# A change to a kernel

A Trainium2 kernel in raw Bass. Each change is traced through the code before it is run; then its result is given, and at the end why.

## The inputs

From the reference program:

~~~python
D_MODEL = 2048
BATCH = 1
SEQ = 512
DEPTH = 1
ATTN_WIDTH = D_MODEL // 2
ATTN_HEAD_DIM = 128
ATTN_HEADS = ATTN_WIDTH // ATTN_HEAD_DIM
DILATED_PATTERNS = ((128, 1), (512, 4), (2048, 16))
ROPE_THETA = 500000.0
ROPE_DIM = ATTN_HEAD_DIM // 4
GLA_VALUE_WIDTH = D_MODEL - ATTN_WIDTH
GLA_KEY_WIDTH = GLA_VALUE_WIDTH // 2
GLA_HEADS = 4
GLA_DK = GLA_KEY_WIDTH // GLA_HEADS
GLA_DV = GLA_VALUE_WIDTH // GLA_HEADS
GLA_GATE_RANK = 16
GLA_GATE_NORMALIZER = 16.0
GLA_CHUNK = 64
IN_SPLITS = (ATTN_WIDTH, ATTN_WIDTH, ATTN_WIDTH,
             GLA_KEY_WIDTH, GLA_KEY_WIDTH, GLA_VALUE_WIDTH, GLA_VALUE_WIDTH,
             GLA_GATE_RANK, GLA_GATE_RANK)
IN_WIDTH = sum(IN_SPLITS)
D_FF = 5632
CONV_WIDTH = 3
EPS = 1e-6
kernel_name = "hymba_gla_dilated_attn_convglu_encoder"
_drawn_inputs = setup_inputs
def setup_inputs(seed: int = 0) -> dict:
    key = jax.random.key(seed)
    ks = jax.random.split(key, 20)
    nrm = lambda k, shape, scale: jax.random.normal(k, shape, jnp.float32) * scale
    gain = lambda k, shape: 1.0 + 0.02 * jax.random.normal(k, shape, jnp.float32)
    L = DEPTH
    return {
        "x": jax.random.normal(ks[0], (BATCH, SEQ, D_MODEL), jnp.float32),
        "norm1_g": gain(ks[1], (L, D_MODEL)),
        "w_in": nrm(ks[2], (L, D_MODEL, IN_WIDTH), D_MODEL ** -0.5),
        "gf_up": nrm(ks[3], (L, GLA_GATE_RANK, GLA_KEY_WIDTH), GLA_GATE_RANK ** -0.5),
        "gf_b": nrm(ks[4], (L, GLA_KEY_WIDTH), 0.1),
        "gb_up": nrm(ks[5], (L, GLA_GATE_RANK, GLA_KEY_WIDTH), GLA_GATE_RANK ** -0.5),
        "gb_b": nrm(ks[6], (L, GLA_KEY_WIDTH), 0.1),
        "gla_norm_g": gain(ks[7], (L, GLA_DV)),
        "attn_norm_g": gain(ks[8], (L, ATTN_WIDTH)),
        "w_out": nrm(ks[9], (L, D_MODEL, D_MODEL), D_MODEL ** -0.5),
        "norm2_g": gain(ks[10], (L, D_MODEL)),
        "w_gate": nrm(ks[11], (L, D_MODEL, D_FF), D_MODEL ** -0.5),
        "w_up": nrm(ks[12], (L, D_MODEL, D_FF), D_MODEL ** -0.5),
        "conv_w": nrm(ks[13], (L, CONV_WIDTH, D_FF), CONV_WIDTH ** -0.5),
        "conv_b": nrm(ks[14], (L, D_FF), 0.02),
        "w_down": nrm(ks[15], (L, D_FF, D_MODEL), D_FF ** -0.5),
        "final_norm_g": gain(ks[16], (D_MODEL,)),
    }
def setup_inputs(seed=0):
    import zlib
    import numpy as np
    out = dict(_drawn_inputs(seed))
    spreads = {}
    factors = {'gf_b': 5.427,
     'gb_b': 5.282,
     'gla_norm_g': 7.73,
     'attn_norm_g': 5.004,
     'norm2_g': 4.596,
     'conv_b': 6.678,
     'final_norm_g': 2.912}
    for name, (base, spread) in spreads.items():
        noise = np.random.default_rng([zlib.crc32(name.encode()), seed]).standard_normal(out[name].shape)
        drawn = base * np.exp(spread * noise) if base else spread * noise
        out[name] = __import__('jax').numpy.asarray(drawn.astype(out[name].dtype))
    for name, factor in factors.items():
        out[name] = (out[name] * factor).astype(out[name].dtype)
    return out
~~~

## The kernel

This version passes the check below. Parts that the changes do not touch are left out, as marked.

~~~python
from contextlib import ExitStack
import concourse.bass as bass
import numpy as np
from concourse import mybir
F32 = mybir.dt.float32
F32R = mybir.dt.float32r
I32 = mybir.dt.int32
ALU = mybir.AluOpType
ACT = mybir.ActivationFunctionType
AX_X = mybir.AxisListType.X
P = 128
S = 512
D = 2048
ST = S // P
KT = D // P
EPS = 1e-6
AW = 1024
AH = 8
HD = AW // AH
ROPE = HD // 4
# ... lines 21 to 23 left out
GH = 4
# ... lines 25 to 27 left out
DV = GV // GH
RANK = 16
CH = 64
NC = S // CH
GSCALE = float(DK) ** -0.5
F = 5632
FT = F // P
G = 4
# ... lines 36 to 42 left out
BLK = 512
KS = 2
SLAB = KS * BLK
NSL = KT // KS
IN_BLOCKS = [("gq", OFF_GQ, "f"), ("gk", OFF_GK, "f"), ("gr0", OFF_GR, "f"), ("gr1", OFF_GR + BLK, "f"),
# ... lines 48 to 50 left out
Z_SLABS = 2
Z_COL = IN_W - P
Z_KS = KT // Z_SLABS
IN0 = Z_SLABS
WG0 = IN0 + NSL * len(IN_BLOCKS)
HALF = NSL // 2
WA0 = WG0 + HALF * (D // BLK)
# ... lines 58 to 60 left out
START = {name: IN0 + NSL * b for b, (name, _, _) in enumerate(IN_BLOCKS)}
def side_pieces():
    side = {}
    def put(n, piece, arg):
        side.setdefault(n, []).append((piece, arg))
# ... lines 66 to 91 stand in the diff
G_N1, G_N2, G_AN, G_GN = 0, KT, 2 * KT, 2 * KT + AH
PCOLS = NROWS + 4 * FT
# ... lines 94 to 99 stand in the diff
    sums, masks = [], []
# ... lines 101 to 114 left out
    half = ROPE // 2
# ... lines 116 to 121 left out
    return floats, toep.astype(np.float32), rope.astype(np.float32), np.concatenate(masks, axis=1)
def encoder_block(nc, x, norm1_g, w_in, gf_up, gf_b, gb_up, gb_b, gla_norm_g, attn_norm_g, w_out,
# ... lines 124 to 127 left out
        return nc.alloc_sbuf_tensor_at(name, shape, dt, offset=offset)
    def sb(name, shape, dt=F32):
# ... lines 130 to 133 left out
    with ctx:
        def sem(name):
            return ctx.enter_context(nc.semaphore(name))
        xT_hi = sb("xT_hi", [P, KT, S], F32R)
        xT_lo = sb("xT_lo", [P, KT, S], F32R)
# ... lines 139 to 141 left out
        tab = sb("tab", [P, 7 * P])
        ident = tab[:, 0:P]
        sums = [tab[:, P * (1 + i):P * (2 + i)] for i in range(6)]
        seen = sb("seen", [P, 2 * P], I32)
        ones = sb("ones", [P, P])
        small = sb("small", [P, 2 * S])
        zrope = sb("zrope", [P, S])
        par = sb("par", [P, PCOLS])
        stat = sb("stat", [P, 64])
# ... lines 151 to 154 left out
        def ar(name, kb, shape, dt=F32):
            return at(name, arena + int(kb * KB), shape, dt)
        xin = [ar(f"xin{s}", 8 * s, [P, D]) for s in range(ST)]
        junk = ar("junk", 64, [P, D])
        prow = ar("prow", 32, [P, 5, P])
# ... lines 160 to 163 left out
        qT = [ar("qT0", 48, [P, 4, S]), ar("qT1", 8, [P, 4, S])]
        kT = [ar("kT0", 56, [P, 4, S]), ar("kT1", 16, [P, 4, S])]
# ... lines 166 to 171 left out
        gg = ar("gg", 86, [P, ST, P])
        gt = ar("gt", 88, [P, S])
        o_acc = ar("o_acc", 90, [P, 2, S])
# ... lines 175 to 195 stand in the diff
        w_in_sem = [sem(f"w_landed{i}") for i in range(RING)]
# ... lines 197 to 200 left out
        hid_added = sem("hid_added")
        act_chain = sem("act_chain")
        dve_chain = sem("dve_chain")
        pool_init = sem("pool_init")
        pool_chain = sem("pool_chain")
        par_t = sem("par_t")
        par_done = sem("par_done")
        ssq_done = sem("ssq_done")
        inv_done = sem("inv_done")
        rstd_done = sem("rstd_done")
        xn_done = sem("xn_done")
        turned = sem("turned")
        xhi_done = sem("xhi_done")
        x_ready = sem("x_ready")
        gate_pre = sem("gate_pre")
        l_done = sem("l_done")
        g_done = sem("g_done")
# ... lines 218 to 225 left out
        kv_used = sem("kv_used")
        o_done = sem("o_done")
        o_saved = sem("o_saved")
        osq_done = sem("osq_done")
        osum_done = sem("osum_done")
        oinv_done = sem("oinv_done")
        orstd_done = sem("orstd_done")
        go_done = sem("go_done")
        in_act = sem("in_act")
        rope_done = sem("rope_done")
        score_done = sem("score_done")
# ... lines 237 to 239 left out
        p_turned = sem("p_turned")
# ... lines 241 to 250 stand in the diff
        conv2 = sem("conv2")
# ... lines 252 to 255 left out
        fsq_done = sem("fsq_done")
        fin_done = sem("fin_done")
        stored = sem("stored")
# ... lines 259 to 266 left out
        out_t = out.rearrange("b (s p) n -> p (b s) n", p=P)
# ... lines 268 to 278 left out
        ORDER = [("gate", i) for i in range(NSL)] + [("down", i) for i in range(2 * (D // BLK))] \
            + [("up", i) for i in range(NSL)]
        FIRST = [w for w in ORDER if w[0] != "down"]
# ... lines 282 to 307 left out
        def _(sp):
# ... lines 309 to 318 left out
            for i, (what, k) in enumerate(FIRST):
                load(FF0 + i, ffn_slab(what, k, 0))
            with sp.Fori(1, NG) as g:
                for i, (what, k) in enumerate(ORDER):
# ... lines 323 to 350 stand in the diff
            pool.dma_start(prow[0:FT, 4, :], conv_b.rearrange("l (r c) -> (l r) c", c=P)).then_inc(tab_in, 16)
            pool.wait_ge(xn_done, ST)
            for i in range(2):
                pool.memset(at_m[i][:, :, :], 0.0).then_inc(pool_init, 1)
                pool.wait_ge(pool_init, 6 + i)
# ... lines 356 to 377 stand in the diff
        @block.tensor
        def _(pe):
# ... lines 380 to 384 left out
            def slab(n0, wait, kind, banks, k0, first, last, free=None, inputs=(xT_hi, xT_lo)):
# ... lines 386 to 388 left out
                for m in range(4):
# ... lines 390 to 392 left out
                    for k in range(KS):
# ... lines 394 to 398 left out
                        mm = three(banks[m][:, :], wh, wl, a, al, first and k == 0, last and k == KS - 1, kind == "f")
                    if m == 3:
# ... lines 401 to 412 stand in the diff
                for s in range(ST):
                    mm = pe.transpose(B[k % 4][:, s * P:(s + 1) * P], src(s), ident)
# ... lines 415 to 438 stand in the diff
            def keys(hd):
                pe.wait_ge(keys_done, hd + 1)
                for t in range(ST):
                    mm = pe.transpose(B[0][:, t * P:(t + 1) * P], e[3][:, t * P:(t + 1) * P], ident)
# ... lines 443 to 447 left out
            def states(hd, part):
# ... lines 449 to 463 left out
                mm.then_inc(kv_done, 1)
            def gla_out(hd):
# ... lines 466 to 471 stand in the diff
                        pe.matmul(B[v][:, c], gv[:, t, h * DV + v * P:h * DV + (v + 1) * P],
# ... lines 473 to 478 left out
            def gla_norm(h):
# ... lines 480 to 483 left out
                for v in range(2):
                    mm = pe.matmul(B[3][:, :], ones[:, :], osq[:, v, :], start=(v == 0), stop=(v == 1))
# ... lines 486 to 499 stand in the diff
                pe.wait_ge(p_done, h + 1)
# ... lines 501 to 504 left out
            def pv(h):
                b, hh = divmod(h, 4)
                pe.wait_ge(pt_act, 2 * h + 2)
                pe.wait_ge(pt_dve, 2 * h + 2)
                if hh == 0:
                    pe.wait_ge(in_act, 1 + 4 * (9 if b == 0 else 12))
                for j in range(ST):
# ... lines 512 to 523 stand in the diff
                    hi, lo = ksplit(w_hi[n][:, :], P), ksplit(w_lo[n][:, :], P)
# ... lines 525 to 535 stand in the diff
                else:
                    b, i = divmod(n - WG0, HALF)
                    k0 = KS * i + (0 if n < WA0 else KT // 2)
                    pe.wait_ge(x_ready, KT + k0 + KS)
                    def out_free(m):
                        if b == 0:
                            pe.wait_ge(in_act, IN_BANKS - 3 + m)
                        else:
                            pe.wait_ge(hid_added, 4 * (b - 1) + m + 1)
                    slab(n, n, "t", A, k0, i == 0, i == HALF - 1, out_free)
# ... lines 546 to 554 stand in the diff
                    n = n0 + i + step * g
                    if what == "down":
                        j, half = divmod(k, 2)
                        if k == 0:
                            pe.wait_ge(alo_done, G * g)
                        def free(m):
# ... lines 561 to 566 left out
                            else:
                                pe.wait_ge(hid_added, added + 4 * (j - 2) + m + 1)
                        slab(n0 + i, n, "t", B if j % 2 == 0 else A, half * KS, half == 0, half == 1, free,
                             (act_hi, act_lo))
# ... lines 571 to 576 stand in the diff
                            else:
                                pe.wait_ge(conv2, G * (g - 1) + m + 1)
                                pe.wait_ge(hid_added, added - 4 + m + 1)
# ... lines 580 to 592 left out
        def _(act):
            chain = [0]
            def link(ins):
                chain[0] += 1
                ins.then_inc(act_chain, 1)
                act.wait_ge(act_chain, chain[0])
            def split(n0, wait, g8):
                slot = n0 % RING
                act.wait_ge(w_in_sem[slot], 16 * (n0 // RING + 1) + 16 * g8)
# ... lines 602 to 609 stand in the diff
                    act.wait_ge(ssq_done, s)
                act.activation(junk[:, :], xin[s][:, :], ACT.Square, accum_out=stat[:, SSQ + s:SSQ + s + 1])\
# ... lines 612 to 626 stand in the diff
                    act.activation(zrope[96:P, :], A[0][96:P, :], ACT.Copy).then_inc(in_act, 1)
# ... lines 628 to 656 left out
            def gate(hd):
                act.wait_ge(gate_pre, hd + 1)
                if hd:
# ... lines 660 to 666 stand in the diff
                act.wait_ge(decay_done, hd + 1)
# ... lines 668 to 696 left out
            def ptrans(h):
                for j in (0, 2):
                    act.wait_ge(p_turned, 4 * h + j + 1)
# ... lines 700 to 721 stand in the diff
                        pieces[piece](arg)
                if n >= WA0 and (n - WA0) % HALF == HALF - 1:
                    j = (n - WA0) // HALF
                    for s in range(ST):
                        act.wait_ge(hid_added, OUT_BANKS // 2 + 4 * j + s + 1)
                        act.activation(sqj[:, :], hid[j][:, s, :], ACT.Square,
                                       accum_out=stat[:, SS2 + 4 * s + j:SS2 + 4 * s + j + 1]).then_inc(ssq_done, 1)
# ... lines 729 to 741 stand in the diff
# ... lines 742 to 760 left out
            for j in range(4):
                for s in range(ST):
                    act.wait_ge(hid_added, OUT_BANKS + DOWN_BANKS * (NG - 1) + 4 * j + s + 1)
                    act.activation(sqj[:, :], hid[j][:, s, :], ACT.Square,
                                   accum_out=stat[:, SS2 + 4 * s + j:SS2 + 4 * s + j + 1]).then_inc(fsq_done, 1)
# ... lines 766 to 771 stand in the diff
            def link(ins):
                chain[0] += 1
                ins.then_inc(dve_chain, 1)
                dve.wait_ge(dve_chain, chain[0])
            def split(n0, wait):
                slot = n0 % RING
                dve.wait_ge(hi_done, wait + 1)
                dve.tensor_tensor(w_lo[slot][:, :], raw[slot][:, :], w_hi[slot][:, :].bitcast(F32), ALU.subtract)\
                    .then_inc(lo_done, 1)
# ... lines 781 to 788 stand in the diff
            for s in range(ST):
                dve.tensor_scalar(xin[s][:, :], xin[s][:, :], stat[:, RSTD + s:RSTD + s + 1], None, ALU.mult)\
                    .then_inc(xn_done, 1)
            def tile_lo(k, g0, seq):
                dve.wait_ge(xhi_done, seq + 1)
# ... lines 794 to 820 stand in the diff
                dve.wait_ge(exp_done, hd + 1)
                dve.wait_ge(in_act, 1 + 8)
# ... lines 823 to 862 left out
            def gla_norm(h):
# ... lines 864 to 868 left out
                for v in range(2):
# ... lines 870 to 872 left out
                    ins = dve.tensor_tensor(go[:, 2 * h + v, :], go[:, 2 * h + v, :], o_acc[:, v, :], ALU.mult)
                ins.then_inc(go_done, 1)
# ... lines 875 to 882 stand in the diff
                                                   accum_out=stat[:, MX + t:MX + t + 1])
                link(ins)
# ... lines 885 to 892 left out
            def ptrans(h):
                for j in (1, 3):
                    dve.wait_ge(p_turned, 4 * h + j + 1)
                    dve.tensor_copy(probT[:, j, :], B[j][:, :]).then_inc(pt_dve, 1)
            def gla_cat(i):
                for c in (2 * i, 2 * i + 1):
# ... lines 899 to 926 stand in the diff
                b, i = divmod(n - WG0, HALF)
                if n >= WG0 and i == HALF - 1:
# ... lines 929 to 931 left out
                    for s in range(ST):
                        if s == 3:
                            dve.wait_ge(slab_done, n + 1)
# ... lines 935 to 943 stand in the diff
                link(dve.tensor_reduce(stat[:, RSTD:RSTD + ST], ss, AX_X, ALU.add))
                inverse(stat[:, RSTD:RSTD + ST], stat[:, RSTD:RSTD + ST], D, inv_done)
# ... lines 946 to 967 stand in the diff
                    if what == "gate" and k == 0:
                        src = par[:, NROWS:].rearrange("p (q f) -> p q f", f=FT)[:, :, bass.ds(g * G, G)]
                        if step:
                            dve.wait_ge(conv2, G * g)
# ... lines 972 to 977 stand in the diff
                            dve.wait_ge(conv1, G * g + m + 1)
                            dve.scalar_tensor_tensor(out=cv[:, m, 1:S], in0=A[m][:, 0:S - 1],
# ... lines 980 to 1012 left out
# ... lines 1013 to 1025 stand in the diff
    import concourse.bacc as bacc
# ... lines 1027 to 1036 left out
~~~

## The check

Each version is built for the chip and then run in the instruction-level simulator with its race detector on. The run must end, and the outputs must be finite and agree with the reference within bounds. A version can fail by a data race, a semaphore race, a deadlock, NaN or inf, wrong values, a read of memory that it has not written, or a refusal by the build. The simulator fills memory that was never written with NaN and refuses most reads of bytes that still belong to an earlier tile.

## Change 1, to the kernel above

~~~diff
--- before.py
+++ after.py
@@ -66,26 +66,24 @@
     first = START["gv0"] + 4
     for hd in range(2 * GH):
         n = first + 4 * hd
-        put(n, "gate", hd)
-        put(n + 1, "decay", hd)
-        put(n + 2, "keys", hd)
-        put(n + 4, "states_a", hd)
-        put(n + 4, "states_b", hd)
-        put(n + 5, "gla_out", hd)
+        for k, piece in enumerate(("gate", "decay", "keys", "states_a", "states_b", "gla_out")):
+            put(n + k, piece, hd)
         if hd % 2:
             put(n + 6, "gla_norm", hd // 2)
-    for h in range(AH // 2):
-        n = START["aq1"] + 6 * h
+    for b in range(2):
+        for i, name in enumerate((f"aq{b}", f"ak{b}")):
+            for m in range(4):
+                put(START[name] + NSL + m, "rotate", (b, i, m))
+    for h in range(AH):
+        n = START["aq1"] + 6 * h if h < 4 else WG0 + 3 * (h - 4)
         for k, piece in enumerate(("scores", "pnorm", "ptrans", "pv")):
             put(n + k, piece, h)
     for i in range(HALF):
         put(START["av1"] + i + 1, "gla_cat", i)
-    for h in range(AH // 2, AH):
-        n = WG0 + 4 * (h - AH // 2)
-        for k, piece in enumerate(("scores", "pnorm", "ptrans", "pv")):
-            put(n + k, piece, h)
-    put(WA0 - 1, "attn_cat", 0)
-    rank = {p: r for r, p in enumerate(("gla_norm", "gla_out", "states_a", "states_b", "keys", "decay", "gate"))}
+    for i in range(2):
+        put(WG0 + 1 + i, "attn_cat", i)
+    put(WA0 - 2, "attn_sum", 0)
+    rank = {p: r for r, p in enumerate(("gla_norm", "gla_out", "gate", "states_a", "states_b", "keys", "decay", "pv"))}
     return {n: sorted(v, key=lambda x: rank.get(x[0], 99)) for n, v in side.items()}
 SIDE = side_pieces()
 NROWS = 2 * KT + AH + 2
@@ -94,6 +92,7 @@
 TAP = [NROWS + k * FT for k in range(3)]
 CBIAS = NROWS + 3 * FT
 TOEP = 2 * S - P
+SCORE_ORDER = (1, 2, 3, 0)
 def constant_tables():
     t = np.arange(P)
     same = (t[:, None] // CH) == (t[None, :] // CH)
@@ -175,21 +174,20 @@
         prob = ar("prob", 64, [P, ST, S])
         probT = ar("probT", 72, [P, ST, S])
         offs = ar("offs", 80, [P, TOEP])
-        sq = ar("sq", 84, [P, S])
+        sq = [ar(f"sq{i}", 84 + 4 * i, [P, S]) for i in range(2)]
         sqsum = ar("sqsum", 86, [P, S])
-        rbc = ar("rbc", 88, [P, S])
-        vcat = [ar(f"vcat{i}", 90 + 2 * i, [P, S]) for i in range(2)]
+        vcat = ar("vcat", 90, [P, 2, S])
         hid = [ar("hid0", 56, [P, ST, BLK]), ar("hid1", 0, [P, ST, BLK]),
                ar("hid2", 32, [P, ST, BLK]), ar("hid3", 40, [P, ST, BLK])]
         act_hi = ar("act_hi", 16, [P, G, S], F32R)
         act_lo = ar("act_lo", 24, [P, G, S], F32R)
         cv = ar("cv", 64, [P, G, S])
-        hn = [ar(f"hn{i}", 72 + 2 * i, [P, ST, P]) for i in range(2)]
+        hn = [ar(f"hn{i}", at_kb, [P, ST, P]) for i, at_kb in enumerate((72, 74, 86, 88))]
         sqj = ar("sqj", 76, [P, BLK])
         gfin = ar("gfin", 78, [P, D])
         acc = [ctx.enter_context(nc.psum_tensor(f"acc{i}", [P, BLK], F32)) for i in range(8)]
         A, B = acc[:4], acc[4:]
-        SSQ, RSTD, SS2, MX, NMX, DEN, RDEN, DEC = 0, 4, 8, 24, 28, 32, 36, 40
+        SSQ, RSTD, SS2, MX, NMX, DEN, RDEN, DEC, ARSTD = 0, 4, 8, 24, 28, 32, 36, 40, 48
         tab_in = sem("tab_in")
         offs_in = sem("offs_in")
         x_in = [sem(f"x_in{s}") for s in range(ST)]
@@ -241,10 +239,14 @@
         pt_act = sem("pt_act")
         pt_dve = sem("pt_dve")
         pv_done = sem("pv_done")
-        oT_done = sem("oT_done")
+        sq_done = sem("sq_done")
+        asum_done = sem("asum_done")
+        ainv_done = sem("ainv_done")
+        arstd_done = sem("arstd_done")
+        gain_in = sem("gain_in")
+        gf_done = sem("gf_done")
+        fin_act = sem("fin_act")
         sqsum_done = sem("sqsum_done")
-        cat_v = sem("cat_v")
-        cat_hi = sem("cat_hi")
         hid_in = [sem(f"hid_in{j}") for j in range(4)]
         hn_done = sem("hn_done")
         conv1 = sem("conv1")
@@ -323,28 +325,27 @@
                     load(LOOP0 - GROUP + i, ffn_slab(what, k, g), g, GROUP)
             for i, (what, k) in enumerate(LAST):
                 load(LAST0 + i, ffn_slab(what, k, NG))
-            for j in range(4):
-                for s in range(ST):
-                    sp.wait_ge(fin_done, 4 * j + s + 1)
-                    sp.dma_start(out_t[:, s, j * BLK:(j + 1) * BLK], hid[j][:, s, :]).then_inc(stored, 16)
-            sp.wait_ge(stored, 16 * 16)
+            for q in range(2):
+                for done, j in ((fin_act, 0), (fin_done, 2)):
+                    for half in range(2):
+                        sp.wait_ge(done, 4 * q + 2 * half + 2)
+                        t = slice(2 * half, 2 * half + 2)
+                        sp.dma_start(out_t[:, t, (j + q) * BLK:(j + q + 1) * BLK], hid[j + q][:, t, :])\
+                            .then_inc(stored, 16)
+            sp.wait_ge(stored, 16 * 8)
         @block.gpsimd
         def _(pool):
             for n, (view, value) in enumerate(((ones[:, :], 1.0), (small[64:96, :], 0.0), (zrope[64:96, :], 0.0),
                                                (zrope[64:65, :], 1.0), (small[96:128, :], 0.0))):
                 pool.memset(view, value).then_inc(pool_init, 1)
                 pool.wait_ge(pool_init, n + 1)
-            pool.dma_start(tab[:, :], tables).then_inc(tab_in, 16)
+            pool.dma_start(tab[:, P:], tables[:, P:]).then_inc(tab_in, 16)
             pool.dma_start(seen[:, :], masks).then_inc(tab_in, 16)
             pool.dma_start(small[0:ROPE, :], rope).then_inc(tab_in, 16)
             for d, (up, bias) in enumerate(((gf_up, gf_b), (gb_up, gb_b))):
                 pool.dma_start(small[64:65, d * GK:(d + 1) * GK], bias).then_inc(tab_in, 16)
                 pool.dma_start(small[96 + RANK * d:96 + RANK * (d + 1), d * GK:(d + 1) * GK], up[0])\
                     .then_inc(tab_in, 16)
-            rows = [(norm1_g, G_N1), (norm2_g, G_N2), (attn_norm_g, G_AN), (gla_norm_g, G_GN)]
-            for src, r in rows:
-                k = src.shape[1] // P
-                pool.dma_start(prow[r:r + k, 0, :], src.rearrange("l (r c) -> (l r) c", c=P)).then_inc(tab_in, 16)
             for k in range(3):
                 pool.dma_start(prow[0:FT, 1 + k, :], conv_w[0, k, :].rearrange("(r c) -> r c", c=P))\
                     .then_inc(tab_in, 16)
@@ -356,22 +357,26 @@
             pool.wait_ge(go_done, GH)
             pool.dma_start(offs[:, :], toep).then_inc(offs_in, 16)
             for h in range(AH):
-                o = qT[h // 4][:, h % 4, :]
-                pool.wait_ge(oT_done, h + 1)
+                pool.wait_ge(sq_done, h + 1)
                 if h == 0:
-                    pool.tensor_tensor(sqsum[:, :], o, o, ALU.mult).then_inc(sqsum_done, 1)
+                    pool.tensor_copy(sqsum[:, :], sq[0][:, :]).then_inc(sqsum_done, 1)
                 else:
                     pool.wait_ge(sqsum_done, h)
-                    pool.tensor_tensor(sq[:, :], o, o, ALU.mult).then_inc(pool_chain, 1)
-                    pool.wait_ge(pool_chain, h)
-                    pool.tensor_tensor(sqsum[:, :], sqsum[:, :], sq[:, :], ALU.add).then_inc(sqsum_done, 1)
+                    pool.tensor_tensor(sqsum[:, :], sqsum[:, :], sq[h % 2][:, :], ALU.add).then_inc(sqsum_done, 1)
                 if h == 3:
                     pool.wait_ge(x_ready, KT + 2 * GH)
                     for j in range(4):
                         pool.dma_start(hid[j][:, :, :], x_t[:, :, j * BLK:(j + 1) * BLK]).then_inc(hid_in[j], 16)
             pool.wait_ge(x_ready, 3 * KT)
             pool.dma_start(gfin[:, :], final_norm_g.partition_broadcast(P)).then_inc(offs_in, 16)
-        n_tab = 16 * (3 + 4 + 4 + 4)
+            pool.wait_ge(offs_in, 32)
+            for j in range(3):
+                for s in range(ST):
+                    pool.wait_ge(fsq_done, 4 * j + s + 1)
+                    h = hid[j][:, s, :]
+                    pool.tensor_tensor(h, h, gfin[:, j * BLK:(j + 1) * BLK], ALU.mult).then_inc(gf_done, 1)
+                    pool.wait_ge(gf_done, 4 * j + s + 1)
+        n_tab = 16 * (3 + 4 + 4)
         IN_BANKS = 1 + 4 * len(IN_BLOCKS)
         OUT_BANKS = 4 * 2 * (D // BLK)
         DOWN_BANKS = 4 * (D // BLK)
@@ -401,12 +406,11 @@
                         mm.then_inc(slab_done, 1)
                     elif last:
                         mm.then_inc(bank_done, 1)
-            pe.wait_ge(tab_in, n_tab)
-            pe.wait_ge(pool_init, 5)
-            for k in range(5):
+            def turn_rows(k):
                 r, c = (NROWS, 0) if k == 0 else (FT, NROWS + (k - 1) * FT)
-                mm = pe.transpose(B[0][:, c:c + r], prow[0:r, k, :], ident[0:r, 0:r])
-            mm.then_inc(par_t, 1)
+                return pe.transpose(B[0][:, c:c + r], prow[0:r, k, :], ident[0:r, 0:r])
+            pe.wait_ge(gain_in, 16 * 5)
+            turn_rows(0).then_inc(par_t, 1)
             def turn_tile(k, src, seq):
                 if seq >= 4:
                     pe.wait_ge(x_ready, seq - 3)
@@ -415,24 +419,27 @@
                 mm.then_inc(turned, 1)
             pe.wait_ge(xn_done, ST)
             pe.wait_ge(par_done, 1)
-            for k in range(KT):
+            def turn_x(k):
                 turn_tile(k, lambda s: xin[s][:, k * P:(k + 1) * P], k)
+            for k in range(4):
+                turn_x(k)
             def gate(hd):
                 h, d = divmod(hd, 2)
-                if hd:
-                    pe.wait_ge(kv_used, 2 * hd)
                 if hd == 0:
                     pe.wait_ge(in_act, 1)
+                    pe.wait_ge(par_done, 2)
                 w = small[64:P, d * GK + h * DK:d * GK + (h + 1) * DK]
                 for t in range(ST):
-                    mm = pe.matmul(B[3][:, t * P:(t + 1) * P], zrope[64:P, t * P:(t + 1) * P], w, start=True, stop=True)
+                    mm = pe.matmul(B[0][:, t * P:(t + 1) * P], zrope[64:P, t * P:(t + 1) * P], w, start=True, stop=True)
                 mm.then_inc(gate_pre, 1)
             def decay(hd):
                 d = hd % 2
                 pe.wait_ge(g_done, hd + 1)
                 if hd:
-                    pe.wait_ge(o_saved, hd)
+                    pe.wait_ge(kv_used, 2 * hd)
                 for i, b in ((1, 2), (2, 3), (0, 1)):
+                    if hd and b == 1:
+                        pe.wait_ge(o_saved, hd)
                     for t in range(ST):
                         mm = pe.matmul(B[b][:, t * P:(t + 1) * P], gg[:, t, :], sums[3 * d + i], start=True, stop=True)
                 mm.then_inc(decay_done, 1)
@@ -466,6 +473,8 @@
                 h, d = divmod(hd, 2)
                 pe.wait_ge(at_masked, hd + 1)
                 pe.wait_ge(kv_used, 2 * hd + 2)
+                if hd + 1 < 2 * GH:
+                    pe.wait_ge(g_done, hd + 2)
                 for v in range(2):
                     for t in range(ST):
                         c = slice(t * P, (t + 1) * P)
@@ -486,14 +495,18 @@
                 mm.then_inc(osum_done, 1)
             def scores(h):
                 b, hh = divmod(h, 4)
-                pe.wait_ge(rope_done, 2 * b + 2)
+                pe.wait_ge(rope_done, 8 * b + 4 + hh + 1)
                 if h == 0:
                     pe.wait_ge(oinv_done, GH)
                     pe.wait_ge(o_saved, 2 * GH)
                 else:
-                    pe.wait_ge(oT_done, h)
+                    pe.wait_ge(pt_act, 2 * h)
                     pe.wait_ge(pt_dve, 2 * h)
-                for t in range(ST):
+                for t in SCORE_ORDER:
+                    if h and t == 0:
+                        pe.wait_ge(sq_done, h)
+                        if h > 4:
+                            pe.wait_ge(x_ready, KT + 2 * GH + h)
                     pe.matmul(B[t][:, :], qT[b][:, hh, t * P:(t + 1) * P], kT[b][:, hh, :], start=True, stop=True)\
                         .then_inc(score_done, 1)
             def ptrans(h):
@@ -512,12 +525,15 @@
                     mm = pe.matmul(B[0][:, :], vv[b][:, j, hh * HD:(hh + 1) * HD], probT[:, j, :],
                                    start=(j == 0), stop=(j == ST - 1))
                 mm.then_inc(pv_done, 1)
-            def attn_cat(_):
+            def attn_sum(_):
                 pe.wait_ge(sqsum_done, AH)
-                pe.matmul(B[1][:, :], ones[:, :], sqsum[:, :], start=True, stop=True).then_inc(osum_done, 1)
+                pe.wait_ge(pt_dve, 2 * AH)
+                for t in range(ST):
+                    mm = pe.matmul(B[1][:, t:t + 1], sqsum[:, t * P:(t + 1) * P], ones[:, 0:1], start=True, stop=True)
+                mm.then_inc(asum_done, 1)
             pieces = {"gate": gate, "decay": decay, "keys": keys, "gla_out": gla_out, "gla_norm": gla_norm,
                       "states_a": lambda hd: states(hd, 0), "states_b": lambda hd: states(hd, 1),
-                      "scores": scores, "ptrans": ptrans, "pv": pv, "attn_cat": attn_cat}
+                      "scores": scores, "ptrans": ptrans, "pv": pv, "attn_sum": attn_sum}
             for n in range(FF0):
                 if n < IN0:
                     pe.wait_ge(lo_done, n + 1)
@@ -525,11 +541,18 @@
                     for k in range(Z_KS):
                         kk = Z_KS * n + k
                         pe.wait_ge(x_ready, kk + 1)
+                        if kk + 4 < KT:
+                            turn_x(kk + 4)
                         mm = three(A[0][:, :], hi[:, k, :], lo[:, k, :], xT_hi[:, kk, :], xT_lo[:, kk, :],
                                    kk == 0, kk == KT - 1, True)
                     mm.then_inc(slab_done, 1)
                 elif n < WG0:
                     b, i = divmod(n - IN0, NSL)
+                    if n == IN0 + 2:
+                        pe.wait_ge(tab_in, n_tab)
+                        for k in range(1, 5):
+                            mm = turn_rows(k)
+                        mm.then_inc(par_t, 1)
                     def in_free(m):
                         pe.wait_ge(in_act, 1 + 4 * (b - 1) + m + 1 if b else 1)
                     slab(n, n, IN_BLOCKS[b][2], A, KS * i, i == 0, i == NSL - 1, in_free)
@@ -546,9 +569,11 @@
                 for piece, arg in SIDE.get(n, ()):
                     if piece in pieces:
                         pieces[piece](arg)
-            for k in range(KT):
+            def turn_h(k):
                 pe.wait_ge(hn_done, k + 1)
-                turn_tile(k, lambda s: hn[k % 2][:, s, :], 2 * KT + k)
+                turn_tile(k, lambda s: hn[k % 4][:, s, :], 2 * KT + k)
+            for k in range(4):
+                turn_h(k)
             def ffn(order, n0, g, step, opening):
                 added = OUT_BANKS + DOWN_BANKS * (g - 1)
                 for i, (what, k) in enumerate(order):
@@ -571,6 +596,8 @@
                     elif what == "gate":
                         if opening == "first":
                             pe.wait_ge(x_ready, 2 * KT + KS * (k + 1))
+                            for t in range(4 + KS * k, min(4 + KS * (k + 1), KT)):
+                                turn_h(t)
                         def free(m):
                             if opening == "first":
                                 pe.wait_ge(hid_added, OUT_BANKS - 4 + m + 1)
@@ -602,8 +629,12 @@
                 if n0 >= RING:
                     act.wait_ge(slab_done, wait - RING + 1)
                 act.activation(w_hi[slot][:, :], raw[slot][:, :], ACT.Copy).then_inc(hi_done, 1)
-            split(0, 0, 0)
-            split(1, 1, 0)
+            act.dma_start(ident, tables[:, 0:P]).then_inc(gain_in, 16)
+            for src, r in ((norm1_g, G_N1), (norm2_g, G_N2), (attn_norm_g, G_AN), (gla_norm_g, G_GN)):
+                k = src.shape[1] // P
+                act.dma_start(prow[r:r + k, 0, :], src.rearrange("l (r c) -> (l r) c", c=P)).then_inc(gain_in, 16)
+            act.wait_ge(par_t, 1)
+            act.activation(par[:, 0:NROWS], B[0][:, 0:NROWS], ACT.Copy).then_inc(par_done, 1)
             for s in range(ST):
                 act.wait_ge(x_in[s], 16)
                 if s:
@@ -612,15 +643,17 @@
                     .then_inc(ssq_done, 1)
             act.wait_ge(inv_done, 1)
             act.activation(stat[:, RSTD:RSTD + ST], stat[:, RSTD:RSTD + ST], ACT.Sqrt).then_inc(rstd_done, 1)
-            act.wait_ge(par_t, 1)
-            act.activation(par[:, :], B[0][:, 0:PCOLS], ACT.Copy).then_inc(par_done, 1)
             act.wait_ge(par_done, 1)
+            split(0, 0, 0)
+            split(1, 1, 0)
             def tile_hi(k, g0, seq):
                 act.wait_ge(turned, seq + 1)
                 act.activation(xT_hi[:, k, :], B[k % 4][:, :], ACT.Copy, scale=par[:, g0 + k:g0 + k + 1])\
                     .then_inc(xhi_done, 1)
             for k in range(KT):
                 tile_hi(k, G_N1, k)
+                if k == KT // 2:
+                    split(2, 2, 0)
             def evac_in(n):
                 if n == IN0 - 1:
                     act.wait_ge(slab_done, IN0)
@@ -660,7 +693,7 @@
                     act.wait_ge(g_done, hd)
                 if hd >= 3:
                     act.wait_ge(go_done, (hd - 1) // 2)
-                link(act.activation(gt[:, :], B[3][:, :], ACT.Abs))
+                link(act.activation(gt[:, :], B[0][:, :], ACT.Abs))
                 link(act.activation(gt[:, :], gt[:, :], ACT.Exp, scale=-1.0))
                 act.activation(gt[:, :], gt[:, :], ACT.Ln, bias=1.0).then_inc(l_done, 1)
             def decay(hd):
@@ -700,22 +733,35 @@
                     act.activation(probT[:, j, :], B[j][:, :], ACT.Copy).then_inc(pt_act, 1)
             def pv(h):
                 act.wait_ge(pv_done, h + 1)
-                act.activation(qT[h // 4][:, h % 4, :], B[0][:, :], ACT.Copy).then_inc(oT_done, 1)
+                if h < 4:
+                    act.activation(qT[0][:, h, :], B[0][:, :], ACT.Copy)
+                else:
+                    act.activation(xT_hi[:, AH + h, :], B[0][:, :], ACT.Copy, scale=par[:, G_AN + h:G_AN + h + 1])\
+                        .then_inc(xhi_done, 1)
+                if h >= 2:
+                    act.wait_ge(sqsum_done, h - 1)
+                act.activation(sq[h % 2][:, :], B[0][:, :], ACT.Square).then_inc(sq_done, 1)
             def gla_cat(i):
                 act.wait_ge(slab_done, START["av1"] + i + 1)
                 for c in (2 * i, 2 * i + 1):
                     act.activation(xT_hi[:, c, :], go[:, c, :], ACT.Copy).then_inc(xhi_done, 1)
-            def attn_cat(_):
-                act.wait_ge(oinv_done, GH + 1)
-                act.activation(rbc[:, :], rbc[:, :], ACT.Sqrt).then_inc(orstd_done, 1)
+            def attn_cat(i):
                 act.wait_ge(slab_done, WG0)
-                for h in range(AH):
-                    act.wait_ge(cat_v, h + 1)
-                    act.activation(xT_hi[:, AH + h, :], vcat[h % 2][:, :], ACT.Copy).then_inc(xhi_done, 1)
+                for h in (2 * i, 2 * i + 1):
+                    act.activation(xT_hi[:, AH + h, :], qT[0][:, h, :], ACT.Copy, scale=par[:, G_AN + h:G_AN + h + 1])\
+                        .then_inc(xhi_done, 1)
+            def attn_sum(_):
+                act.wait_ge(ainv_done, 1)
+                act.activation(stat[:, ARSTD:ARSTD + ST], stat[:, ARSTD:ARSTD + ST], ACT.Sqrt).then_inc(arstd_done, 1)
             pieces = {"gate": gate, "decay": decay, "keys": keys, "gla_out": gla_out, "gla_norm": gla_norm,
-                      "scores": scores, "ptrans": ptrans, "pv": pv, "gla_cat": gla_cat, "attn_cat": attn_cat}
+                      "scores": scores, "ptrans": ptrans, "pv": pv, "gla_cat": gla_cat, "attn_cat": attn_cat,
+                      "attn_sum": attn_sum}
             for n in range(FF0):
-                split(n + 2, n + 2, 0)
+                if n:
+                    split(n + 2, n + 2, 0)
+                if n == IN0 + 2:
+                    act.wait_ge(par_t, 2)
+                    act.activation(par[:, NROWS:], B[0][:, NROWS:PCOLS], ACT.Copy).then_inc(par_done, 1)
                 evac_in(n)
                 for piece, arg in SIDE.get(n, ()):
                     if piece in pieces:
@@ -729,13 +775,16 @@
                         act.wait_ge(ssq_done, ST + 4 * j + s + 1)
             act.wait_ge(inv_done, 2)
             act.activation(stat[:, RSTD:RSTD + ST], stat[:, RSTD:RSTD + ST], ACT.Sqrt).then_inc(rstd_done, 1)
-            for k in range(KT):
+            for k in range(4):
                 tile_hi(k, G_N2, KT + k)
             def ffn(order, n0, g, step):
                 for i, (what, k) in enumerate(order):
                     n = n0 + i + step * g
                     if not (n0 + i >= LAST0 + len(LAST) - 2 and not step):
                         split(n0 + i + 2, n + 2, (step // RING) * g)
+                    if order is FIRST and what == "gate":
+                        for t in range(4 + KS * k, min(4 + KS * (k + 1), KT)):
+                            tile_hi(t, G_N2, KT + t)
                     if what == "gate" and k == NSL - 1:
                         for m in range(4):
                             act.wait_ge(gpar_done, g + 1)
@@ -766,6 +815,12 @@
                     act.wait_ge(fsq_done, 4 * j + s + 1)
             act.wait_ge(inv_done, 3)
             act.activation(stat[:, RSTD:RSTD + ST], stat[:, RSTD:RSTD + ST], ACT.Sqrt).then_inc(rstd_done, 1)
+            act.wait_ge(rstd_done, 3)
+            for j in range(2):
+                for s in range(ST):
+                    act.wait_ge(gf_done, 4 * j + s + 1)
+                    act.activation(hid[j][:, s, :], hid[j][:, s, :], ACT.Copy, scale=stat[:, RSTD + s:RSTD + s + 1])\
+                        .then_inc(fin_act, 1)
         @block.vector
         def _(dve):
             chain = [0]
@@ -781,8 +836,6 @@
             def inverse(src, dst, width, waited):
                 link(dve.tensor_scalar(dst, src, 1.0 / width, EPS, ALU.mult, ALU.add))
                 dve.reciprocal(dst, dst).then_inc(waited, 1)
-            split(0, 0)
-            split(1, 1)
             dve.wait_ge(ssq_done, ST)
             inverse(stat[:, SSQ:SSQ + ST], stat[:, RSTD:RSTD + ST], D, inv_done)
             dve.wait_ge(rstd_done, 1)
@@ -794,27 +847,31 @@
                 dve.scalar_tensor_tensor(out=xT_lo[:, k, :], in0=B[k % 4][:, :], scalar=par[:, g0 + k:g0 + k + 1],
                                          in1=xT_hi[:, k, :].bitcast(F32), op0=ALU.mult, op1=ALU.subtract)\
                     .then_inc(x_ready, 1)
+            split(0, 0)
+            split(1, 1)
             dve.wait_ge(par_done, 1)
             for k in range(KT):
                 tile_lo(k, G_N1, k)
-            def rotate(block_t, seq):
-                swap = [(r + ROPE // 2) % ROPE for r in range(ROPE)]
-                for m in range(4):
-                    dve.wait_ge(in_act, seq + m + 1)
-                    src = block_t[0:ROPE, m, :]
-                    link(dve.stream_shuffle(zrope[0:ROPE, :], src, swap))
-                    link(dve.tensor_tensor(zrope[0:ROPE, :], zrope[0:ROPE, :], small[0:ROPE, S:2 * S], ALU.mult))
-                    link(dve.tensor_tensor(src, src, small[0:ROPE, 0:S], ALU.mult))
-                    ins = dve.tensor_tensor(src, src, zrope[0:ROPE, :], ALU.add)
-                    if m < 3:
-                        link(ins)
-                    else:
-                        ins.then_inc(rope_done, 1)
+                if k == KT // 2:
+                    split(2, 2)
+            swap = [(r + ROPE // 2) % ROPE for r in range(ROPE)]
+            def rotate(arg):
+                b, i, m = arg
+                dve.wait_ge(in_act, 1 + 4 * (6 + 3 * b + i) + m + 1)
+                src = (qT, kT)[i][b][0:ROPE, m, :]
+                if rotated:
+                    dve.wait_ge(rope_done, len(rotated))
+                rotated.append(arg)
+                link(dve.stream_shuffle(zrope[0:ROPE, :], src, swap))
+                dve.tensor_tensor(zrope[0:ROPE, :], zrope[0:ROPE, :], small[0:ROPE, S:2 * S], ALU.mult)
+                link(dve.tensor_tensor(src, src, small[0:ROPE, 0:S], ALU.mult))
+                dve.tensor_tensor(src, src, zrope[0:ROPE, :], ALU.add).then_inc(rope_done, 1)
+            rotated = []
             def gate(hd):
                 dve.wait_ge(l_done, hd + 1)
                 if hd:
                     dve.wait_ge(decay_done, hd)
-                dve.scalar_tensor_tensor(out=gg[:, :, :].rearrange("p t k -> p (t k)"), in0=B[3][:, :], scalar=0.0,
+                dve.scalar_tensor_tensor(out=gg[:, :, :].rearrange("p t k -> p (t k)"), in0=B[0][:, :], scalar=0.0,
                                          in1=gt[:, :], op0=ALU.min, op1=ALU.subtract).then_inc(g_done, 1)
             def decay(hd):
                 h = hd // 2
@@ -875,8 +932,8 @@
             def scores(h):
                 if h == 0:
                     dve.wait_ge(offs_in, 16)
-                for t in range(ST):
-                    dve.wait_ge(score_done, 4 * h + t + 1)
+                for i, t in enumerate(SCORE_ORDER):
+                    dve.wait_ge(score_done, 4 * h + i + 1)
                     x0 = S - P - t * P
                     ins = dve.tensor_tensor_reduce(out=prob[:, t, :], in0=B[t][:, :], in1=offs[:, x0:x0 + S],
                                                    scale=ASCALE, scalar=-3e38, op0=ALU.add, op1=ALU.max,
@@ -899,28 +956,31 @@
                     dve.wait_ge(xhi_done, KT + c + 1)
                     dve.tensor_tensor(xT_lo[:, c, :], go[:, c, :], xT_hi[:, c, :].bitcast(F32), ALU.subtract)\
                         .then_inc(x_ready, 1)
-            def attn_cat(_):
-                dve.wait_ge(osum_done, GH + 1)
-                inverse(B[1][:, :], rbc[:, :], AW, oinv_done)
-                dve.wait_ge(orstd_done, GH + 1)
-                for h in range(AH):
-                    v = vcat[h % 2]
-                    dve.scalar_tensor_tensor(out=v[:, :], in0=qT[h // 4][:, h % 4, :],
-                                             scalar=par[:, G_AN + h:G_AN + h + 1], in1=rbc[:, :],
-                                             op0=ALU.mult, op1=ALU.mult).then_inc(cat_v, 1)
+            def pv(h):
+                if h >= 4:
                     dve.wait_ge(xhi_done, KT + AH + h + 1)
-                    dve.tensor_tensor(xT_lo[:, AH + h, :], v[:, :], xT_hi[:, AH + h, :].bitcast(F32), ALU.subtract)\
+                    dve.wait_ge(sq_done, h + 1)
+                    dve.scalar_tensor_tensor(out=xT_lo[:, AH + h, :], in0=B[0][:, :],
+                                             scalar=par[:, G_AN + h:G_AN + h + 1],
+                                             in1=xT_hi[:, AH + h, :].bitcast(F32), op0=ALU.mult, op1=ALU.subtract)\
                         .then_inc(x_ready, 1)
-                    dve.wait_ge(x_ready, KT + AH + h + 1)
+            def attn_cat(i):
+                for h in (2 * i, 2 * i + 1):
+                    dve.wait_ge(xhi_done, KT + AH + h + 1)
+                    dve.scalar_tensor_tensor(out=xT_lo[:, AH + h, :], in0=qT[0][:, h, :],
+                                             scalar=par[:, G_AN + h:G_AN + h + 1],
+                                             in1=xT_hi[:, AH + h, :].bitcast(F32), op0=ALU.mult, op1=ALU.subtract)\
+                        .then_inc(x_ready, 1)
+            def attn_sum(_):
+                dve.wait_ge(asum_done, 1)
+                inverse(B[1][:, 0:ST], stat[:, ARSTD:ARSTD + ST], AW, ainv_done)
             pieces = {"gate": gate, "decay": decay, "keys": keys, "gla_out": gla_out, "gla_norm": gla_norm,
                       "states_a": lambda hd: states(hd, 0), "states_b": lambda hd: states(hd, 1),
-                      "scores": scores, "pnorm": pnorm, "ptrans": ptrans, "gla_cat": gla_cat, "attn_cat": attn_cat}
-            rotations = {START[name] + NSL - 1: (t, seq) for name, t, seq in
-                         (("aq0", qT[0], 1 + 24), ("ak0", kT[0], 1 + 28), ("aq1", qT[1], 1 + 36), ("ak1", kT[1], 1 + 40))}
+                      "scores": scores, "pnorm": pnorm, "ptrans": ptrans, "pv": pv, "gla_cat": gla_cat,
+                      "attn_cat": attn_cat, "attn_sum": attn_sum, "rotate": rotate}
             for n in range(FF0):
-                split(n + 2, n + 2)
-                if n in rotations:
-                    rotate(*rotations[n])
+                if n:
+                    split(n + 2, n + 2)
                 for piece, arg in SIDE.get(n, ()):
                     if piece in pieces:
                         pieces[piece](arg)
@@ -935,9 +995,13 @@
                         else:
                             dve.wait_ge(bank_done, 3 * (len(IN_BLOCKS) + b) + s + 1)
                         h = hid[j][:, s, :]
-                        if b >= 4:
+                        if b < 4:
+                            dve.tensor_tensor(h, h, A[s][:, :], ALU.add).then_inc(hid_added, 1)
+                        else:
+                            dve.wait_ge(arstd_done, 1)
                             dve.wait_ge(hid_added, 4 * (b - 4) + s + 1)
-                        dve.tensor_tensor(h, h, A[s][:, :], ALU.add).then_inc(hid_added, 1)
+                            dve.scalar_tensor_tensor(out=h, in0=A[s][:, :], scalar=stat[:, ARSTD + s:ARSTD + s + 1],
+                                                     in1=h, op0=ALU.mult, op1=ALU.add).then_inc(hid_added, 1)
             def row_norm(count, waited):
                 dve.wait_ge(waited, count)
                 ss = stat[:, SS2:SS2 + 16].rearrange("p (s j) -> p s j", j=4)
@@ -946,22 +1010,25 @@
             row_norm(ST + 16, ssq_done)
             dve.wait_ge(rstd_done, 2)
             def scale_tile(k):
-                if k >= 2:
-                    dve.wait_ge(turned, KT + k - 1)
+                if k >= 4:
+                    dve.wait_ge(turned, KT + k - 3)
                 j, c = divmod(k, 4)
                 for s in range(ST):
-                    ins = dve.tensor_scalar(hn[k % 2][:, s, :], hid[j][:, s, c * P:(c + 1) * P],
+                    ins = dve.tensor_scalar(hn[k % 4][:, s, :], hid[j][:, s, c * P:(c + 1) * P],
                                             stat[:, RSTD + s:RSTD + s + 1], None, ALU.mult)
                 ins.then_inc(hn_done, 1)
-            scale_tile(0)
-            for k in range(KT):
-                if k + 1 < KT:
-                    scale_tile(k + 1)
+            def turned_lo(k):
                 dve.wait_ge(xhi_done, 2 * KT + k + 1)
                 dve.scalar_tensor_tensor(out=xT_lo[:, k, :], in0=B[k % 4][:, :],
                                          scalar=par[:, G_N2 + k:G_N2 + k + 1],
                                          in1=xT_hi[:, k, :].bitcast(F32), op0=ALU.mult, op1=ALU.subtract)\
                     .then_inc(x_ready, 1)
+                if k + 4 < KT:
+                    scale_tile(k + 4)
+            for k in range(4):
+                scale_tile(k)
+            for k in range(4):
+                turned_lo(k)
             def ffn(order, n0, g, step):
                 for i, (what, k) in enumerate(order):
                     n = n0 + i + step * g
@@ -972,6 +1039,9 @@
                         dve.tensor_copy(gpar[:, :, :], src).then_inc(gpar_done, 1)
                     if not (n0 + i >= LAST0 + len(LAST) - 2 and not step):
                         split(n0 + i + 2, n + 2)
+                    if order is FIRST and what == "gate":
+                        for t in range(4 + KS * k, min(4 + KS * (k + 1), KT)):
+                            turned_lo(t)
                     if what == "gate" and k == NSL - 1:
                         dve.wait_ge(gpar_done, g + 1)
                         for m in range(4):
@@ -1013,13 +1083,16 @@
             ffn(LAST, LAST0, 0, 0)
             row_norm(16, fsq_done)
             dve.wait_ge(rstd_done, 3)
+            for s in range(ST):
+                dve.wait_ge(gf_done, 8 + s + 1)
+                dve.tensor_scalar(hid[2][:, s, :], hid[2][:, s, :], stat[:, RSTD + s:RSTD + s + 1], None, ALU.mult)\
+                    .then_inc(fin_done, 1)
             dve.wait_ge(offs_in, 32)
-            for j in range(4):
-                for s in range(ST):
-                    h = hid[j][:, s, :]
-                    dve.scalar_tensor_tensor(out=h, in0=h, scalar=stat[:, RSTD + s:RSTD + s + 1],
-                                             in1=gfin[:, j * BLK:(j + 1) * BLK], op0=ALU.mult, op1=ALU.mult)\
-                        .then_inc(fin_done, 1)
+            for s in range(ST):
+                h = hid[3][:, s, :]
+                dve.scalar_tensor_tensor(out=h, in0=h, scalar=stat[:, RSTD + s:RSTD + s + 1],
+                                         in1=gfin[:, 3 * BLK:4 * BLK], op0=ALU.mult, op1=ALU.mult)\
+                    .then_inc(fin_done, 1)
 _NAMES = ["x", "norm1_g", "w_in", "gf_up", "gf_b", "gb_up", "gb_b", "gla_norm_g", "attn_norm_g", "w_out",
           "norm2_g", "w_gate", "w_up", "conv_w", "conv_b", "w_down", "final_norm_g"]
 def kernel(**inputs):
~~~

### Trace

1. The hunks in order.
- Side table: GLA pieces go to n..n+5, rotate becomes a piece, attention heads 4 to 7 are spaced by 3, attn_cat is split in two, attn_sum is new, the ranks change.
- SCORE_ORDER is added.
- Arena: `sq` at 84/88, `vcat` reshaped, `rbc` gone, four `hn` at 72/74/86/88, stat column ARSTD = 48.
- Semaphores: sq_done, asum_done, ainv_done, arstd_done, gain_in, gf_done and fin_act in; oT_done, cat_v and cat_hi out.
- SP: eight stores. Pool: partial table load, sqsum from sq, gfin products.
- PE: row turns split, x turns interleaved, gate in B[0], new scores waits, attn_sum, h turns interleaved.
- ACT and DVE: the counterparts, with attention RMS applied after w_out.

2. Start-up. ACT issues ident plus four gain DMAs, 5*16 = 80, and PE waits `gain_in, 16 * 5`. `turn_rows(0)` fills B[0] columns 0:42, and ACT copies them with par_done 1. Pool's tab_in has 3+4+4 = 11 DMAs, 176 = n_tab. PE no longer waits pool_init, but every Pool DMA follows pool_init 5, so the tab_in wait at n = 4 orders ones, small and zrope before the gates.

3. Late conv rows: at n = 4 PE transposes into B[0] columns 42:218. Is B[0] free? Its last tile is 12, and the z slabs waited x_ready up to 16. prow (32 to 34.5 KB) misses xin (0 to 32 KB). The first big evacuation is block gq, after slab 9, behind these transposes on PE. `gate(0)` waits `par_done, 2`. In order.

4. Interleaved x turns. Slab 0, kk = 0: x_ready 1, then turn_x(4), whose own wait is x_ready 1. kk = 11 turns 15. The slab needs lo_done 1; ACT and DVE split 0 and 1 before their tiles. Split 2 comes after tile 8, whose turn is issued at kk = 4, and slab 0 needs only tiles 0 to 7. Even a ring of two would not lock. The loops skip the split at n = 0, so slab 2 is split once on each side.

5. GLA. first = 38. Around n+4 the PE order is gate(hd+1), states_b(hd); at n+5 gla_out(hd), decay(hd+1); at n+6 gla_norm, keys(hd+1). Gate writes B[0] with no wait for hd > 0. The previous B[0] content is the keys transpose at n+2; states_a at n+3 lies between, and its waits are in left-out lines 449-463, so that point stays partly unseen. gla_out overwrites B[0] only after `g_done, hd + 2`, and DVE's gate follows l_done, so both gate readers are past. keys(hd+1) follows decay's `o_saved, hd`. decay takes banks 2 and 3 after kv_used and bank 1 after o_saved. ACT gate(3) wants go_done 1: gla_norm(0) sits at first+10, gate(3) at first+12. No cycle.

6. Rotation. Blocks aq0, ak0, aq1, ak1 have indices 6, 7, 9, 10, giving in_act bases 25, 29, 37, 41 as before. Rotates run at 58..61, 66..69, 82..85, 90..93. scores(0) at 74 wants rope_done 5, scores(3) 8, scores(4) at 98 wants 13. The unlinked zrope multiply is covered by the following linked multiply, since the VectorE queue is strict FIFO and the wait is on the later instruction; the next rotate waits rope_done.

7. Scores banks. h = 1: pt_act 2 and pt_dve 2 free the ptrans banks; bank 0 comes last, after sq_done 1. h = 5 also waits x_ready 16+8+5 = 29: 16 tiles, 8 GLA, 4 attn_cat, 1 from pv(4). h = 7 wants 31, after pv(6). At WG0+3 pv(4) has rank 7 and scores(5) 99, so pv comes first on all engines. DVE uses `4 * h + i + 1` with bank t, matching PE's order.

8. pv and a bank collision. The Trainium skill's PSUM page says ACT and DVE reads of one bank and quadrant collide. ACT reads B[0] for xT_hi and then Square; DVE waits both xhi_done and `sq_done, h + 1`, so it reads alone. sq slots: ACT pv(2) waits sqsum_done 1, pv(7) waits 6; each means the older slot was consumed.

9. ACT writes qT[0][:, h] for h < 4 with no increment. Is attn_cat's read ordered? For h = 3, sq_done 4 comes from the following ACT instruction; PE scores(4) bank 0 waits for it, DVE's row maximum needs that bank, and ACT's scores work for head 4 precedes attn_cat at 99. DVE reads qT[0] after xhi_done. xT tiles 8.. are overwritten only after `slab_done, WG0`. Counts run KT+AH+h+1 for h = 0..7 in true order: attn_cat at 99 and 100, pv(4..7) at 101, 104, 107, 110.

10. attn_sum at WA0-2 = 112. sqsum_done 8 and pt_dve 16 release B[1]. The lhsT is [128,128] and ones[:, 0:1] is [128,1], so each output column holds token sums on partitions. Four start flags clear bits, not data. The row factor sqrt(1/(mean+eps)) multiplies A[s] for b >= 4, which has token rows; gain is already in xT. Algebra agrees. DVE waits arstd_done 1.

11. Arena. offs ends at 83.5; sq0 84-86, sqsum 86-88 (gg, dead), sq1 88-90 (gt, dead after head 7). hn at 86 and 88 is first written after all w_out additions. gfin is 78-86, touching none of the four hn. The hid loads follow sq_done 4 and x_ready 24; qT[0] at 48-56 is untouched by hid.

12. FFN turns. Start: hn 0..3 scaled, turned_lo(0..3) scales 4..7. Gate k = 0 waits x_ready 34 and turns 4 and 5; k = 5 turns 14 and 15; k = 6 none. scale_tile(4) waits turned 17, the turn of tile 0, since KT + k - 3 = 17. ACT and DVE handle the same t after the split. The last gate waits 48.

13. Ending. Pool multiplies hid 0..2 after the matching fsq_done, twelve gf_done counts. ACT scales hid 0 and 1 after rstd_done 3; DVE scales 2 after gf_done 9..12 and does 3 itself. SP waits 2, 4, 6, 8 on each semaphore; two column blocks per side, halves of two tiles: eight stores, 128. Every tile is covered once.

14. Removed names: no printed line still uses oT_done, cat_v or rbc; reshaped vcat has no printed user, and left-out lines cannot be settled. The riskiest access is gate's B[0] write, closed on the later side by `pe.wait_ge(g_done, hd + 2)` and on the earlier side only through states_a. The forecast is a pass, with a race in B[0] as the residual risk.

Verdict before the run: it passes the check (chance of passing: 79 in 100).

### Result

The version passed the check.

## Why change 1 passed

A near version failed with a data race:

~~~text
PsumBankConflict: PSUM bank conflict (core 0): DVE READ(acc4) and the earlier Activation READ(acc4) both use PSUM bank 4, partitions 0-31, and nothing orders them: the earlier instruction is Activation instruction #317 and engine DVE is only synchronized with Activation instructions through #316.
Prior Instruction I-7131 : ACT Activation wait:S[sqsum_done]>=3 out=[dt.float32@sq0_99_set:[[512, 128], [1, 512]]] in=[dt.float32@acc4_set:[[512, 128], [1, 512]], 0, 1, 0] func=ActivationFunctionType.Square  update:S[sq_done]++1
[cut]
~~~

From that version to this one:

~~~diff
--- before.py
+++ after.py
@@ -248,5 +248,4 @@
         fin_act = sem("fin_act")
         sqsum_done = sem("sqsum_done")
-        cat_v = sem("cat_v")
         hid_in = [sem(f"hid_in{j}") for j in range(4)]
         hn_done = sem("hn_done")
@@ -961,4 +960,5 @@
                 if h >= 4:
                     dve.wait_ge(xhi_done, KT + AH + h + 1)
+                    dve.wait_ge(sq_done, h + 1)
                     dve.scalar_tensor_tensor(out=xT_lo[:, AH + h, :], in0=B[0][:, :],
                                              scalar=par[:, G_AN + h:G_AN + h + 1],
~~~

The place most easily broken is `B[0]` after `pv(h)` for heads 4 to 7. The change lets two engines read that bank: ACT writes `xT_hi` from it and then runs the `ACT.Square` into `sq[h % 2]`, while DVE computes `xT_lo` from `in0=B[0][:, :]`. `dve.wait_ge(xhi_done, KT + AH + h + 1)` covers only the first ACT read. The Square is the next ACT instruction and carries its own increment, `sq_done`. `dve.wait_ge(sq_done, h + 1)` puts DVE behind it.

The near version lacks that wait. Its message names acc4, which is `B[0]`: DVE READ against the earlier ACT Square, with DVE synchronized only through #316 while the Square is #317. The Square waits `sqsum_done` >= 3, which is `h - 1` for h = 4, the first head on this path, and it writes sq0, as `sq[4 % 2]` should. DVE's wait on `xhi_done` ends at the instruction just before it.

The deciding rule is in the message and on the Trainium skill's PSUM page: two engines on one bank and quadrant must be ordered, reads against reads included. The page measured ScalarE-read with VectorE-read raising the error on trn2, so that version would likely be harmed on a chip too (not run). The other edited line, the unused `cat_v`, orders nothing.

The trace in hindsight. The forecast was right. Step 8 decided it: it cited the read-against-read rule and closed it with `sq_done, h + 1`, the very line the near version lacks. The recounted numbers hold: 176 for `n_tab`, `x_ready` 29 and 31, attn_sum at slab 112, turned 17, 128 for the stores. Step 5 rested in part on left-out lines for gate's write to `B[0]`, and step 14 on unseen users of `vcat`; the pass settles both doubts for the simulator only. The closing choice of that gate write as the riskiest access was less apt than step 8's bank.

To carry over. When a change makes a second engine read a PSUM bank that another engine reads in several instructions, check that the wait covers the last of those reads, not the first whose result is needed.
